# A change to a kernel

A Trainium2 kernel in Tile for eight cores. Each change is traced through the code before it is run; then its result is given, and at the end why.

## The inputs

From the reference program:

~~~python
D_MODEL = 1024
BATCH = 1
SEQ = 2048
DEPTH = 2
HGRN_HEADS = 4
HGRN_KEY = 128
HGRN_VAL = 128
HGRN_KW = HGRN_HEADS * HGRN_KEY
HGRN_VW = HGRN_HEADS * HGRN_VAL
HGRN_CHUNK = 64
POOL_WINDOWS = (2, 4, 8, 16)
POOL_GROUP = 128
POOL_WIDTH = POOL_GROUP * len(POOL_WINDOWS)
FOX_HEADS = 16
FOX_HEAD_DIM = 64
FOX_WIDTH = FOX_HEADS * FOX_HEAD_DIM
FOX_BLOCK = 128
EVEN_IN = 2 * HGRN_KW + 2 * HGRN_VW + 2 * POOL_WIDTH
EVEN_MIX = HGRN_VW + POOL_WIDTH
ODD_IN = 4 * FOX_WIDTH + FOX_HEADS
N_EVEN = (DEPTH + 1) // 2
N_ODD = DEPTH // 2
EPS = 1e-6
kernel_name = 'hybrid_hgrn2_pool_fox_adaln'
_drawn_inputs = setup_float32
def setup_float32(seed: int = 0) -> dict:
    key = jax.random.key(0)
    ks = jax.random.split(key, 16)
    nrm = jax.random.normal
    f32 = jnp.float32
    return {
        'x': nrm(ks[0], (BATCH, SEQ, D_MODEL), f32),
        'c': nrm(ks[1], (BATCH, D_MODEL), f32),
        'norm_g': 1.0 + 0.05 * nrm(ks[2], (DEPTH, D_MODEL), f32),
        'ada_w': 0.5 * D_MODEL ** -0.5 * nrm(ks[3], (DEPTH, D_MODEL, 3 * D_MODEL), f32),
        'ada_b': 0.02 * nrm(ks[4], (DEPTH, 3 * D_MODEL), f32),
        'hgrn_lb': 0.1 * nrm(ks[5], (DEPTH + 1, HGRN_KW), f32),
        'even_w_in': D_MODEL ** -0.5 * nrm(ks[6], (N_EVEN, D_MODEL, EVEN_IN), f32),
        'hgrn_onorm_g': 1.0 + 0.05 * nrm(ks[7], (N_EVEN, HGRN_VW), f32),
        'pool_w': POOL_GROUP ** -0.5 * nrm(ks[8], (N_EVEN, len(POOL_WINDOWS), POOL_GROUP, POOL_GROUP), f32),
        'pool_scale': 1.0 + 0.05 * nrm(ks[9], (N_EVEN, POOL_WIDTH), f32),
        'even_w_out': EVEN_MIX ** -0.5 * nrm(ks[10], (N_EVEN, EVEN_MIX, D_MODEL), f32),
        'odd_w_in': D_MODEL ** -0.5 * nrm(ks[11], (N_ODD, D_MODEL, ODD_IN), f32),
        'fox_b_f': jax.random.uniform(ks[12], (N_ODD, FOX_HEADS), f32, 1.0, 4.0),
        'fox_qnorm_g': 1.0 + 0.05 * nrm(ks[13], (N_ODD, FOX_HEAD_DIM), f32),
        'fox_knorm_g': 1.0 + 0.05 * nrm(ks[14], (N_ODD, FOX_HEAD_DIM), f32),
        'odd_w_out': FOX_WIDTH ** -0.5 * nrm(ks[15], (N_ODD, FOX_WIDTH, D_MODEL), f32),
    }
def setup_float32(seed=0):
    import zlib
    import numpy as np
    out = dict(_drawn_inputs(seed))
    spreads = {}
    factors = {'norm_g': 2.843,
     'ada_b': 3.086,
     'hgrn_lb': 7.319,
     'hgrn_onorm_g': 7.71,
     'pool_scale': 8.0,
     'fox_qnorm_g': 8.0,
     'fox_knorm_g': 8.0}
    for name, (base, spread) in spreads.items():
        noise = np.random.default_rng([zlib.crc32(name.encode()), seed]).standard_normal(out[name].shape)
        drawn = base * np.exp(spread * noise) if base else spread * noise
        out[name] = __import__('jax').numpy.asarray(drawn.astype(out[name].dtype))
    for name, factor in factors.items():
        out[name] = (out[name] * factor).astype(out[name].dtype)
    return out
def setup_inputs():
    return {k: jnp.asarray(v).astype(jnp.bfloat16) for k, v in setup_float32(0).items()}
~~~

## The kernel

This version passes the check below. Parts that the changes do not touch are left out, as marked.

~~~python
import numpy as np
import ml_dtypes
import concourse.bass as bass
from concourse import mybir
from concourse.kernels.custom_comms.mesh import tile_mesh_allgather_device, tile_mesh_alltoall_device
F32 = mybir.dt.float32
BF = mybir.dt.bfloat16
FP = mybir.dt.float16
U16 = mybir.dt.uint16
AF = mybir.ActivationFunctionType
ALU = mybir.AluOpType
AX = mybir.AxisListType
EPS = 1e-6
ALL = ("core_a", "core_b", "hbm")
GROUPS = [list(range(8))]
LEVELS = (64, 32, 16)
NIMG = 6
def input_shard_spec():
    return {"ada_w": (None, None, ALL), "ada_b": (None, ALL)}
def _consts():
    p = np.arange(128)[:, None]
    f = np.arange(128)[None, :]
# ... lines 23 to 36 left out
    tab = np.zeros((8, 128, 80), np.float32)
# ... lines 38 to 49 left out
def kernel(tc, ins, outs):
# ... lines 51 to 55 left out
    tab_d = nc.inline_tensor(tab_np, name="tab")
    def seq(after, before, why):
        tc.add_manual_dep(after.ins, before.ins.name,
                          mybir.DependencyInfo(mybir.DependencyClass.NoSync, mybir.DependencyReason.DATA), reason=why)
    big = []
    def big_dma(dst, src, gate=None, **kw):
        d = sp.dma_start(out=dst, in_=src, **kw)
        sync = mybir.DependencyInfo(mybir.DependencyClass.Sync, mybir.DependencyReason.DATA)
        if len(big) >= 3:
            tc.add_manual_dep(d.ins, big[-3].ins.name, sync, reason="window")
        if gate:
            tc.add_manual_dep(d.ins, gate.pop().ins.name, sync, reason="gate")
        big.append(d)
        return d
    pid = sp.partition_id()
    def lnexp(after):
        t = act.preload_act_table_set("natural_log_exp_and_others")
        if after is not None:
            seq(t, after, "table set")
        return t
    lnexp(None)
    with tc.tile_pool(name="keep", bufs=1) as keep:
        wp_cm = tc.tile_pool(name="wp", bufs=1)
        wp = wp_cm.__enter__()
        def wload(src, n=512, gate=None):
            t = wp.tile([128, 8, n], BF, name="wcol", bufs=8)
            v = src.rearrange("(k p) c -> p k c", p=128)
            for kh in range(2):
                big_dma(t[:, kh * 4:kh * 4 + 4, :], v[:, kh * 4:kh * 4 + 4, :], gate=gate)
            return t
        xa = keep.tile([128, 2, 1024], BF, name="xa")
        xh = keep.tile([16, 1024], BF, name="xh")
        x2 = ins["x"][0]
        ida = keep.tile([128, 256], U16, name="ida")
        img = keep.tile([128, NIMG * 128], U16, name="img_sb")
        tab = keep.tile([128, 80], F32, name="tab_sb")
        prm = keep.tile([64, 128], BF, name="prm")
        dve.memset(prm[:], 0.0)
        rows = {}
        r0 = 0
        def prow(eng, name, ap, n, width=128, off=0):
            nonlocal r0
            eng.dma_start(out=prm[r0:r0 + n, off:off + width], in_=ap)
            rows[name] = r0
            r0 += n
# ... lines 101 to 129 left out
        ones_b = keep.tile([128, 128], BF, name="ones_b")
        dve.memset(ones_b[:], 1.0)
        eps_t = keep.tile([128, 1], F32, name="eps_t")
        dve.memset(eps_t[:], EPS)
        prf = keep.tile([128, 64], F32, name="prf")
        modg = [keep.tile([128, 8, 3], F32, name=f"modg{l}") for l in range(2)]
        mod = keep.tile([128, 2, 24], F32, name="mod")
        gs = keep.tile([128, 2, 8], F32, name="gs")
        xT = keep.tile([128, 8, 256], BF, name="xT")
        x1T = keep.tile([128, 8, 256], F32, name="x1T")
        h1T = keep.tile([128, 8, 256], FP, name="h1T")
        xsq = keep.tile([128, 8, 256], BF, name="xsq")
        rb = keep.tile([128, 256], F32, name="rb")
        onesf = keep.tile([128, 256], BF, name="onesf")
        dve.memset(onesf[:], 1.0)
        pw = keep.tile([128, 4, 128], BF, name="pw")
        wfl = keep.tile([128, 8, 32], BF, name="wfl")
        cmask = keep.tile([128, 512], BF, name="cmask")
        dve.memset(cmask[:, 0:384], 0.0)
        dve.tensor_copy(out=cmask[:, 384:512], in_=negu)
        gbs = keep.tile([128, 1024], F32, name="gbs")
        w1 = {}
        wo0, wo1 = [], []
        def loads0(after):
            gate = [after]
            for name, off in (("q", 0), ("i", 1024), ("u", 2048), ("gb", 2560), ("ga", 1536)):
                w0[name] = wload(ins["even_w_in"][0, :, off:off + 512], gate=gate)
            big_dma(pw[:], ins["pool_w"][0].rearrange("g c d -> c g d"))
            for hf in range(2):
                wo0.append(wload(ins["even_w_out"][0, :, hf * 512:hf * 512 + 512]))
        def loads1(after):
            gate = [after]
            for d in range(2):
                big_dma(wfl[:, :, d * 16:d * 16 + 16], ins["odd_w_in"][0, :, 4096:4112].rearrange("(k p) c -> p k c", p=128), gate=gate,
                        allow_slow_non_contiguous=True)
            for name, off in (("k", 1024), ("q", 0), ("v", 2048), ("g", 3072)):
                w1[name] = [wload(ins["odd_w_in"][0, :, off + hf * 512:off + hf * 512 + 512], gate=gate) for hf in range(2)]
            for hf in range(2):
                wo1.append(wload(ins["odd_w_out"][0, :, hf * 512:hf * 512 + 512]))
        with tc.tile_pool(name="l0", bufs=1) as l0:
            hT = [l0.tile([128, 272], FP, name=f"hT{k}") for k in range(8)]
            with tc.psum_pool(name="ps0", bufs=1) as ps0, tc.tile_pool(name="xnp", bufs=1) as xnp:
                prt = ps0.tile([128, 64], BF, name="prt")
# ... lines 173 to 175 left out
                ex = keep.tile([128, 8], F32, name="ex")
# ... lines 177 to 179 left out
                cond = keep.tile([128, 8], FP, name="cond")
                dve.tensor_tensor(cond[:], cfull, ex[:], ALU.mult)
                mps = ps0.tile([128, 8], F32, name="mps")
                mmine = keep.tile([128, 2, 3], F32, name="mmine")
                def ada(l):
                    for j in range(3):
                        for k in range(8):
                            pe.matmul(mps[:, l * 3 + j:l * 3 + j + 1], adw[l][:, k, j * 128:j * 128 + 128], cond[:, k:k + 1],
                                      start=(k == 0), stop=(k == 7))
                    dve.tensor_tensor(mmine[:, l, :], mps[:, l * 3:l * 3 + 3], prf[:, rows["ada_b"] + l * 3:rows["ada_b"] + l * 3 + 3], ALU.add)
                    tile_mesh_allgather_device(tc, modg[l][:], mmine[:, l, :], "R p f -> S p R f", replica_groups=GROUPS)
                ada(0)
                ss = xnp.tile([128, 4], F32, name="ss")
                sqj = xnp.tile([128, 1024], BF, name="sqj")
# ... lines 194 to 196 left out
                xhf = xnp.tile([16, 1024], BF, name="xhf")
                dve.tensor_tensor(xhf[:], xh[:], xh[:], ALU.mult)
                dve.tensor_reduce(ss[0:16, 2:3], xhf[:], AX.X, ALU.add)
                rinv = xnp.tile([128, 4], F32, name="rinv")
                act.activation(rinv[:], ss[:], AF.Ln, scale=1.0 / 1024, bias=eps_t[:])
                act.activation(rinv[:], rinv[:], AF.Exp, scale=-0.5)
                xn = xnp.tile([128, 2, 1024], FP, name="xn")
                xnh = xnp.tile([16, 1024], FP, name="xnh")
# ... lines 205 to 207 left out
                tps = [ps0.tile([128, 1024], FP, name=f"tp{i}") for i in range(3)]
                txs = [ps0.tile([128, 1024], BF, name=f"tx{i}") for i in range(2)]
# ... lines 210 to 214 left out
                def modulation(l):
                    m = dve.tensor_copy(out=mod[:, l, :].rearrange("p (r j) -> p r j", j=3), in_=modg[l][:])
                    dve.scalar_tensor_tensor(gs[:, l, :], mod[:, l, 8:16], 1.0, prf[:, rows["norm_g"] + 8 * l:rows["norm_g"] + 8 * l + 8],
                                             ALU.add, ALU.mult)
                    return m
# ... lines 220 to 239 left out
                lmx = keep.tile([128, 4], F32, name="lmx")
                dve.tensor_tensor(lmx[:], lbp[:, 0, :], lbp[:, 1, :], ALU.max)
                dve.tensor_tensor(lmx[:], lmx[:], lbp[:, 2, :], ALU.max)
                lex = keep.tile([128, 3, 4], F32, name="lex")
# ... lines 244 to 246 left out
                lsum = keep.tile([128, 4], F32, name="lsum")
# ... lines 248 to 250 left out
                lb = keep.tile([128, 4], F32, name="lb")
                dve.tensor_tensor(lb[:], lex[:, 0, :], lsum[:], ALU.mult)
                omlb = keep.tile([128, 4], F32, name="omlb")
                dve.tensor_scalar(omlb[:], lb[:], -1.0, 1.0, ALU.mult, ALU.add)
                nomlb = keep.tile([128, 4], F32, name="nomlb")
                dve.tensor_scalar(nomlb[:], lb[:], 1.0, -1.0, ALU.mult, ALU.add)
            sf = l0.tile([128, 4, 256], F32, name="sf")
            sga = l0.tile([128, 4, 256], F32, name="sga")
            sgb = l0.tile([128, 4, 256], F32, name="sgb")
            vv = l0.tile([128, 2, 512], BF, name="vv")
            qq = l0.tile([128, 4, 256], BF, name="qq")
            uu = l0.tile([128, 4, 272], F32, name="uu")
            mixed = l0.tile([128, 8, 256], BF, name="mixed")
            psA_cm = tc.psum_pool(name="psA", bufs=1)
            psA = psA_cm.__enter__()
            def bank(tag, shape, dt=F32):
                return psA.tile(shape, dt, name="b" + tag, tag=tag, bufs=2 if tag == "C" else 3)
            def proj_fm(wt, c2, tag="B"):
                ps = bank(tag, [128, 2, 256])
                for c in range(2):
                    for k in range(8):
                        pe.matmul(ps[:, c, :], wt[:, k, (c2 * 2 + c) * 128:(c2 * 2 + c) * 128 + 128], hT[k][:, 16:272],
                                  start=(k == 0), stop=(k == 7))
                return ps
            def sigmoid(dst, src):
                act.activation(dst, src, AF.Exp, scale=-1.0)
                dve.tensor_scalar(dst, dst, 1.0e18, 1.0, ALU.min, ALU.add)
                act.activation(dst, dst, AF.Ln)
                return act.activation(dst, dst, AF.Exp, scale=-1.0)
            lf = l0.tile([128, 4, 256], F32, name="lf")
            key = l0.tile([128, 4, 256], BF, name="key")
            cum = l0.tile([128, 4, 256], F32, name="cum")
            kd = l0.tile([128, 4, 256], BF, name="kd")
            snd = l0.tile([128, 520], BF, name="snd")
# ... lines 285 to 300 left out
            ed = l0.tile([128, 4, 256], BF, name="ed", bufs=2)
# ... lines 302 to 306 left out
            kdT = l0.tile([128, 8, 128], BF, name="kdT")
# ... lines 308 to 315 left out
            rcv = l0.tile([128, 8, 520], BF, name="rcv")
            def flat(t):
                return t[:].rearrange("p h t -> p (h t)")
            dls = {}
            for hw in LEVELS:
                nb = 1024 // (2 * hw)
                dl = l0.tile([128, 4, 256], F32, name="dl", bufs=4)
# ... lines 323 to 330 left out
            db = l0.tile([128, 4, 256], F32, name="db", tag="dl", bufs=4)
# ... lines 332 to 334 left out
            SC = l0.tile([128, 8, 128], BF, name="SC")
            dve.memset(SC[:], 0.0)
            ops = [bank("C", [128, 2, 256]) for _ in range(2)]
            XS = l0.tile([128, 4, 128], BF, name="XS")
            ncm = l0.tile([128, 4], F32, name="ncm")
            dve.tensor_scalar(ncm[:], cum[:, :, 127], -1.0, None, ALU.mult)
            el = l0.tile([128, 4, 256], BF, name="el", tag="ed", bufs=2)
            xl = l0.tile([128, 4, 256], BF, name="xl", bufs=2)
# ... lines 343 to 351 left out
            for c2 in range(2):
                ps = bank("B", [128, 272])
                for k in range(8):
                    pe.matmul(ps[:], w0["u"][:, k, c2 * 128:c2 * 128 + 128], hT[k][:], start=(k == 0), stop=(k == 7))
                act.copy(uu[:, c2, :], ps[:])
            lps = [bank("A", [128, 4, 128]) for _ in range(2)]
            for hw in LEVELS:
                el = l0.tile([128, 4, 256], BF, name="el", tag="ed", bufs=2)
                act.activation(el[:], dls[hw][:], AF.Exp)
                xl = l0.tile([128, 4, 256], BF, name="xl", bufs=2)
                def v3(t):
                    return flat(t).rearrange("p (b w) -> p b w", w=2 * hw)
                dve.tensor_tensor(v3(xl)[:, :, 0:hw], v3(el)[:, :, 0:hw], v3(key)[:, :, 0:hw], ALU.mult)
                dve.tensor_tensor(v3(xl)[:, :, hw:], v3(el)[:, :, hw:], v3(qq)[:, :, hw:], ALU.mult)
                for b in range(8):
                    o = (b % 2) * 128
                    if hw == 64:
                        xb = xl[:, b // 2, o:o + 128]
                        pe.matmul(lps[b // 4][:, b % 4, :], xb, xb, start=True, stop=True, skip_group_check=True)
                    else:
                        for s in range(0, 128, 2 * hw):
                            pe.matmul(lps[b // 4][s:s + hw, b % 4, s + hw:s + 2 * hw], xl[:, b // 2, o + s:o + s + hw],
                                      xl[:, b // 2, o + s + hw:o + s + 2 * hw], start=True, stop=True, skip_group_check=True,
                                      tile_position=(0, s))
            for i2 in range(2):
                dve.copy_predicated(SC[:, i2 * 4:i2 * 4 + 4, :], lev_mask.unsqueeze(1).to_broadcast([128, 4, 128]), lps[i2][:])
            for c2 in range(2, 4):
                ps = bank("B", [128, 272])
                for k in range(8):
                    pe.matmul(ps[:], w0["u"][:, k, c2 * 128:c2 * 128 + 128], hT[k][:], start=(k == 0), stop=(k == 7))
                act.copy(uu[:, c2, :], ps[:])
            dve.tensor_scalar(uu[:, :, 0:16], uu[:, :, 0:16], tab[:, 8:9], None, ALU.mult)
            eb = l0.tile([128, 4, 256], BF, name="eb", tag="ed", bufs=2)
            act.activation(eb[:], db[:], AF.Exp)
            xq = l0.tile([128, 4, 256], BF, name="xq")
            dve.tensor_tensor(xq[:], eb[:], qq[:], ALU.mult)
            en = l0.tile([128, 4, 256], BF, name="en", tag="ed", bufs=2)
            act.activation(en[:], db[:], AF.Exp, scale=-1.0)
            xk = l0.tile([128, 4, 256], BF, name="xk")
            dve.tensor_tensor(xk[:], en[:], key[:], ALU.mult)
            lps = [bank("A", [128, 4, 128]) for _ in range(2)]
            for b in range(8):
# ... lines 394 to 397 left out
            def gate(nm, sg, prm_name):
                for c2 in range(2):
                    ps = proj_fm(w0[nm], c2)
                    sigmoid(sg[:, c2 * 2:c2 * 2 + 2, :], ps[:])
                    for c in range(2):
                        h = c2 * 2 + c
                        dve.scalar_tensor_tensor(sg[:, h, :], ps[:, c, :], prf[:, rows[prm_name] + h:rows[prm_name] + h + 1],
                                                 sg[:, h, :], ALU.mult, ALU.mult)
            gate("gb", sgb, "pscale")
            pl = l0.tile([128, 4, 256], BF, name="pl")
            cur = uu
            for gi, w in enumerate((2, 4, 8, 16)):
                nx = l0.tile([128, 4, 272], F32, name="nx", tag="dl", bufs=4)
                d = w // 2
                pool_e.tensor_tensor(nx[:, gi:, w - 1:], cur[:, gi:, w - 1:], cur[:, gi:, w - 1 - d:272 - d], ALU.add)
                dve.tensor_tensor(nx[:, gi, 16:32], nx[:, gi, 16:32], tab[:, 16 + 16 * gi:32 + 16 * gi], ALU.mult)
                dve.scalar_tensor_tensor(pl[:, gi, :], nx[:, gi, 16:], 1.0 / w, uu[:, gi, 16:], ALU.mult, ALU.subtract)
                cur = nx
            with tc.high_priority():
                qe = l0.tile([128, 4, 256], BF, name="qe")
                ec = l0.tile([128, 4, 256], BF, name="ec", tag="ed", bufs=2)
                act.activation(ec[:], cum[:], AF.Exp)
                dve.tensor_tensor(qe[:], ec[:], qq[:], ALU.mult)
                Lm = l0.tile([128, 8, 4], F32, name="Lm")
                lm_i = dve.tensor_tensor(Lm[:], rcv[:, :, 512:516], rcv[:, :, 516:520], ALU.add)
                loads1(lm_i)
                dve.tensor_tensor(Lm[:], Lm[:], tab[:, 0:8].unsqueeze(2).to_broadcast([128, 8, 4]), ALU.mult)
                W = l0.tile([128, 8, 4], F32, name="W")
                dve.memset(W[:], 0.0)
                for j in range(5, -1, -1):
                    dve.tensor_tensor(W[:, j, :], W[:, j + 1, :], Lm[:, j + 1, :], ALU.add)
                act.activation(W[:], W[:], AF.Exp)
                dve.tensor_tensor(W[:, 0:7, :], W[:, 0:7, :], tab[:, 0:7].unsqueeze(2).to_broadcast([128, 7, 4]), ALU.mult)
                Sb = l0.tile([128, 4, 128], BF, name="Sb")
                Sps = bank("B", [128, 4, 128])
                for h in range(4):
                    hv = slice(h * 128, h * 128 + 128)
                    Wd = l0.tile([128, 7, 128], BF, name="Wd", bufs=2)
                    for j in range(7):
                        dve.tensor_scalar(Wd[:, j, :], ident_b, W[:, j, h:h + 1], None, ALU.mult)
                        pe.matmul(Sps[:, h, :], Wd[:, j, :], rcv[:, j, hv], start=(j == 0), stop=(j == 6))
                    act.copy(Sb[:, h, :], Sps[:, h, :])
# ... lines 440 to 447 left out
            for g2 in range(2):
# ... lines 449 to 451 left out
                dve.tensor_tensor(mixed[:, 4 + g2 * 2:6 + g2 * 2, :], ps[:], sgb[:, g2 * 2:g2 * 2 + 2, :], ALU.mult)
            pso = [bank("B" if i < 3 else "A", [128, 2, 256]) for i in range(4)]
            def outp(kk, first):
                for j in range(8):
                    for n_, k in enumerate(kk):
                        pe.matmul(pso[j // 2][:, j % 2, :], wo0[j // 4][:, k, (j % 4) * 128:(j % 4) * 128 + 128], mixed[:, k, :],
                                  start=(first and n_ == 0 and j % 2 == 0), stop=(not first and n_ == len(kk) - 1), skip_group_check=True)
                    if not first:
                        dve.scalar_tensor_tensor(x1T[:, j, :], pso[j // 2][:, j % 2, :], mod[:, 0, 16 + j:17 + j], xT[:, j, :], ALU.mult, ALU.add)
            outp(range(4, 8), True)
            osq = l0.tile([128, 4, 256], BF, name="osq")
            orr = l0.tile([128, 4, 256], F32, name="orr", tag="dl", bufs=4)
            for c2 in range(2):
                cs = slice(c2 * 2, c2 * 2 + 2)
                nps = bank("A", [128, 2, 256])
                act.activation(osq[:, cs, :], ops[c2][:], AF.Square)
                pe.matmul(nps[:], ones_b[:], osq[:, cs, :], start=True, stop=True)
                act.activation(orr[:, cs, :], nps[:], AF.Ln, scale=1.0 / 128, bias=eps_t[:])
                act.activation(orr[:, cs, :], orr[:, cs, :], AF.Exp, scale=-0.5)
                dve.tensor_tensor(sga[:, cs, :], sga[:, cs, :], orr[:, cs, :], ALU.mult)
                dve.tensor_tensor(mixed[:, cs, :], ops[c2][:], sga[:, cs, :], ALU.mult)
            outp(range(0, 4), False)
        l1_cm = tc.tile_pool(name="l1", bufs=1, reuse_waits="tile")
        l1 = l1_cm.__enter__()
        x1h = l1.tile([128, 8, 256], FP, name="x1h")
        KS = l1.tile([64, 8, 2, 256], FP, name="KS")
        QS = l1.tile([64, 8, 2, 256], FP, name="QS")
        VS = l1.tile([128, 8, 2, 2, 66], BF, name="VS")
        KK = l1.tile([97, 8, 2, 256], FP, name="KK")
        QQ = l1.tile([97, 8, 2, 256], FP, name="QQ")
        VA = l1.tile([128, 8, 2, 2, 66], BF, name="VA")
        sg1 = l1.tile([128, 8, 256], BF, name="sg1")
        with tc.tile_pool(name="l1t", bufs=1, reuse_waits="tile") as lt:
            nps = bank("C", [128, 256])
            for j in range(8):
                act.activation(xsq[:, j, :], x1T[:, j, :], AF.Square)
                pe.matmul(nps[:], ones_b[:], xsq[:, j, :], start=(j == 0), stop=(j == 7))
            act.activation(rb[:], nps[:], AF.Ln, scale=1.0 / 1024, bias=eps_t[:])
            act.activation(rb[:], rb[:], AF.Exp, scale=-0.5)
            for j in range(8):
                tmp = lt.tile([128, 256], F32, name="tmp", bufs=3)
                dve.tensor_tensor(tmp[:], x1T[:, j, :], rb[:], ALU.mult)
                h1_i = act.activation(h1T[:, j, :], tmp[:], AF.Identity, scale=gs[:, 1, j:j + 1], bias=mod[:, 1, j:j + 1])
            P = slice(64, 96)
            fps = bank("C", [128, 256])
# ... lines 497 to 499 left out
            with tc.high_priority():
                az = lt.tile([128, 256], F32, name="az")
                mz = lt.tile([128, 256], F32, name="mz")
                act.activation(az[P, :], fps[P, :], AF.Abs, bias=bf_c)
                act.activation(az[P, :], az[P, :], AF.Exp, scale=-1.0)
                act.activation(az[P, :], az[P, :], AF.Ln, bias=1.0)
                dve.tensor_scalar(mz[P, :], fps[P, :], bf_c, 0.0, ALU.add, ALU.min)
                dve.tensor_tensor(mz[P, :], mz[P, :], az[P, :], ALU.subtract)
                cf = lt.tile([128, 256], F32, name="cf")
                dve.tensor_tensor_scan(cf[P, :], onesf[P, :], mz[P, :], 0.0, ALU.mult, ALU.add)
                tot = lt.tile([128, 2], F32, name="tot")
                dve.memset(tot[:], 0.0)
                dve.tensor_copy(out=tot[P, 0:1], in_=cf[P, 255:256])
                totg = lt.tile([128, 8, 2], F32, name="totg")
                tile_mesh_allgather_device(tc, totg[:], tot[:], "R p f -> S p R f", replica_groups=GROUPS)
                tm = lt.tile([128, 8], F32, name="tm")
                dve.tensor_tensor(tm[P, :], totg[P, :, 0], tab[P, 0:8], ALU.mult)
                offs = lt.tile([128, 1], F32, name="offs")
                dve.tensor_reduce(offs[P, :], tm[P, :], AX.X, ALU.add)
                ncf = lt.tile([128, 256], F32, name="ncf")
                dve.tensor_scalar(ncf[P, :], cf[P, :], offs[P, :], -1.0 / 16, ALU.add, ALU.mult)
                nhi = lt.tile([128, 256], FP, name="nhi")
                dve.tensor_copy(out=nhi[P, :], in_=ncf[P, :])
                dve.tensor_scalar(ncf[P, :], ncf[P, :], tab[P, 10:11], None, ALU.mult)
                nsd = lt.tile([128, 256], FP, name="nsd")
                dve.scalar_tensor_tensor(nsd[P, :], nhi[P, :], tab[P, 9:10], ncf[P, :], ALU.mult, ALU.add)
                for h in range(2):
                    tile_mesh_allgather_device(tc, KK[P, :, h, :], nsd[P, :], "R p f -> S p R f", replica_groups=GROUPS)
            for h in range(2):
                dve.tensor_scalar(QQ[P, :, h, :], onesf[P, :].unsqueeze(1).to_broadcast([32, 8, 256]), tab[P, 11 + h:12 + h], None, ALU.mult)
            pool_e.memset(KK[96:97, :, :, :], -16.0)
            pool_e.memset(VS[:, :, :, :, 64:66], 1.0)
            pool_e.tensor_copy(out=x1h[:], in_=x1T[:])
            def qk(wt, dst, gname, gscale):
                gcol = lt.tile([128, 1], F32, name="gcol", bufs=2)
                dve.tensor_scalar(gcol[:], prf[:, rows[gname]:rows[gname] + 1], gscale, None, ALU.mult)
                for c2 in range(4):
                    ps = bank("B", [128, 2, 256])
                    for c in range(2):
                        for k in range(8):
                            pe.matmul(ps[:, c, :], wt[c2 // 2][:, k, (c2 % 2 * 2 + c) * 128:(c2 % 2 * 2 + c) * 128 + 128], h1T[:, k, :],
                                      start=(k == 0), stop=(k == 7))
                    sq = lt.tile([128, 2, 256], BF, name="sq", bufs=2)
                    act.activation(sq[:], ps[:], AF.Square)
                    ns = bank("A", [128, 2, 256])
                    pe.matmul(ns[:], blk1, sq[:], start=True, stop=True)
                    ri = lt.tile([128, 2, 256], F32, name="ri", bufs=2)
                    act.activation(ri[:], ns[:], AF.Ln, scale=1.0 / 64, bias=eps_t[:])
                    li = act.activation(ri[:], ri[:], AF.Exp, scale=-0.5)
                    for hh in range(2):
                        s = slice(hh * 64, hh * 64 + 64)
                        dve.scalar_tensor_tensor(dst[0:64, c2 * 2:c2 * 2 + 2, hh, :], ps[s], gcol[s], ri[s], ALU.mult, ALU.mult)
                return li
            qk(w1["k"], KS, "kg", 1.0)
            tile_mesh_alltoall_device(tc, KK[0:64].rearrange("p c h t -> p c (h t)"), KS[:].rearrange("p c h t -> p c (h t)"), replica_groups=GROUPS)
            qk(w1["q"], QS, "qg", 0.125)
            tile_mesh_alltoall_device(tc, QQ[0:64].rearrange("p c h t -> p c (h t)"), QS[:].rearrange("p c h t -> p c (h t)"), replica_groups=GROUPS)
            for a in range(2):
                for hf in range(2):
                    ps = bank("B", [128, 512])
                    for k in range(8):
                        pe.matmul(ps[:], h1T[:, k, a * 128:a * 128 + 128], w1["v"][hf][:, k, :],
                                  start=(k == 0), stop=(k == 7))
                    act.copy(VS[:, hf * 4:hf * 4 + 4, a, :, 0:64], ps[:].rearrange("p (c h d) -> p c h d", d=64, h=2))
            tile_mesh_alltoall_device(tc, VA[:].rearrange("p c a h d -> p c (a h d)"), VS[:].rearrange("p c a h d -> p c (a h d)"), replica_groups=GROUPS)
            dg = lt.tile([128, 8, 128], FP, name="dg")
            onesh = lt.tile([128, 128], FP, name="onesh")
            dve.memset(onesh[:], 1.0)
            for hf in range(2):
                gb = bank("C", [128, 512])
                for j in range(4):
                    d_i = dve.tensor_scalar(dg[:, hf * 4 + j, :], ident_h, mod[:, 1, 16 + hf * 4 + j:17 + hf * 4 + j], None, ALU.mult)
                    tc.add_manual_dep(d_i.ins, h1_i.ins.name, mybir.DependencyInfo(mybir.DependencyClass.Sync, mybir.DependencyReason.DATA),
                                      reason="after the norm")
                    pe.matmul(gb[:, j * 128:j * 128 + 128], onesh[:], dg[:, hf * 4 + j, :], start=True, stop=True)
                act.copy(gbs[:, hf * 512:hf * 512 + 512], gb[:])
        with tc.tile_pool(name="att", bufs=1, reuse_waits="tile") as at:
            OT = [at.tile([128, 8, 128], BF, name=f"OT{p}") for p in range(2)]
            OR = [at.tile([128, 8, 128], BF, name=f"OR{p}") for p in range(2)]
            def ktok(h, lo, n, np_):
                if n <= 256 - lo % 256:
                    return KK[0:np_, lo // 256, h, lo % 256:lo % 256 + n]
                return KK[0:np_, lo // 256:(lo + n) // 256, h, :]
            wg = [t[:].bitcast(FP) for t in wo1]
            sgs = [(0, 0), (0, 1), (0, 2), (0, 3), (1, 3), (1, 2), (1, 1), (1, 0)]
            NS = len(sgs)
            mxs, mhs, Os, PTs, Ons = {}, {}, {}, {}, {}
            def p1_chunks(n):
                p, s_ = sgs[n]
                return [(n, b, c, h, min(512, (4 * s_ + p + 2 * b + 1) * 128 - c * 512))
                        for b in range(2) for c in range((4 * s_ + p + 2 * b) // 4 + 1) for h in range(2)]
            def emit_p1(n, b, c, h, w):
                p, s_ = sgs[n]
                i0 = 4 * s_ + p
                if n not in mxs:
                    mxs[n] = at.tile([128, 2, 2, 4], F32, name="mx", bufs=3)
                    if i0 // 4 != (i0 + 2) // 4:
                        dve.memset(mxs[n][:], -1.0e30)
                mx = mxs[n]
                i = i0 + 2 * b
                S = bank("A", [128, 512])
                q_l = QQ[0:96, i // 2, h, p * 128:p * 128 + 128]
                parts = [(0, 256), (256, 128)] if w == 384 else [(0, w)]
                for si, (a0, wd) in enumerate(parts):
                    pe.matmul(S[:, a0:a0 + wd], q_l, ktok(h, c * 512 + a0, wd, 96), start=(si == 0), stop=True, skip_group_check=True)
                if c == i // 4:
                    sj = at.tile([128, 512], BF, name="sj", bufs=2)
                    dve.tensor_tensor_reduce(out=sj[:, 0:w], in0=S[:, 0:w], in1=cmask[:, 512 - w:512], scale=1.0,
                                             scalar=-1.0e30, op0=ALU.add, op1=ALU.max, accum_out=mx[:, b, h, c:c + 1])
                else:
                    dve.tensor_reduce(mx[:, b, h, c:c + 1], S[:, 0:w], AX.X, ALU.max)
            def emit_m(n):
                p, s_ = sgs[n]
                mc = at.tile([128, 2, 2], F32, name="mc", bufs=2)
                dve.tensor_reduce(mc[:], mxs[n][:, :, :, 0:(4 * s_ + p + 2) // 4 + 1], AX.X, ALU.max)
                mhs[n] = at.tile([128, 2, 2], FP, name="mh", bufs=3)
                dve.tensor_scalar(mhs[n][:], mc[:], 1.0 / 16, None, ALU.mult)
            def emit_R(n):
                p, s_ = sgs[n]
                R = bank("B", [128, 2, 2, 128])
                for h in range(2):
                    for b in range(2):
                        pe.matmul(R[96:97, h, b, :], mhs[n][:, b, h:h + 1], ident_h, start=(h == 0 and b == 0), stop=True, tile_position=(0, 96),
                                  skip_group_check=True)
                act.copy(QQ[96:97, 2 * s_:2 * s_ + 2, :, p * 128:p * 128 + 128].rearrange("o r h t -> o h r t"), R[96:97])
            def emit_ST(n, j):
                p, s_ = sgs[n]
                i0 = 4 * s_ + p
                ST = bank("B", [128, 512])
                PT = at.tile([128, 512], BF, name="PT", bufs=6)
                lst = []
                if j <= i0:
                    for h in range(2):
                        pe.matmul(ST[:, h * 256:h * 256 + 256], ktok(h, j * 128, 128, 97), QQ[0:97, 2 * s_:2 * s_ + 2, h, p * 128:p * 128 + 128],
                                  start=(h == 0), stop=True, skip_group_check=True)
                        if j == i0:
                            pe.matmul(ST[:, h * 256:h * 256 + 128], id256, negl, start=False, stop=True, skip_group_check=True)
                        for b in range(2):
                            lst.append((j, b, h, slice(h * 256 + b * 128, h * 256 + b * 128 + 128)))
                else:
                    for jj in range(2):
                        for h in range(2):
                            o = (jj * 2 + h) * 128
                            pe.matmul(ST[:, o:o + 128], ktok(h, (j + jj) * 128, 128, 97), QQ[0:97, 2 * s_ + 1, h, p * 128:p * 128 + 128],
                                      start=(jj == 0 and h == 0), stop=True, skip_group_check=True)
                            if jj == 1:
                                pe.matmul(ST[:, o:o + 128], id256, negl, start=False, stop=True, skip_group_check=True)
                            lst.append((j + jj, 1, h, slice(o, o + 128)))
                e = act.activation(PT[:], ST[:], AF.Exp)
                if n == 1 and j == 0:
                    for hf in range(2):
                        for k in range(8):
                            g = pool_e.tensor_tensor(wg[hf][:, k, :], wo1[hf][:, k, :], gbs[:, hf * 512:hf * 512 + 512], ALU.mult)
                            tc.add_manual_dep(g.ins, e.ins.name, mybir.DependencyInfo(mybir.DependencyClass.Sync, mybir.DependencyReason.DATA),
                                              reason="after the exchanges")
                PTs[n, j] = (PT, lst)
            def emit_PV(n, j):
                if n not in Os:
                    Os[n] = bank("C", [128, 2, 2, 65])
                PT, lst = PTs[n, j]
                for (jk, b, h, sl) in lst:
                    pe.matmul(Os[n][:, b, h, :], PT[:, sl], VA[:, jk // 2, jk % 2, h, 0:65], start=(jk == 0 and b == 0 and h == 0),
                              stop=True, skip_group_check=True)
            def emit_N(n):
                O = Os[n]
                rec = at.tile([128, 2, 2, 1], F32, name="rec", bufs=2)
                dve.reciprocal(rec[:], O[:, :, :, 64:65])
                Ons[n] = at.tile([128, 2, 2, 64], BF, name="On", bufs=2)
                dve.tensor_tensor(Ons[n][:], O[:, :, :, 0:64], rec[:].to_broadcast([128, 2, 2, 64]), ALU.mult)
            def emit_T(n):
                p, s_ = sgs[n]
                T = bank("B", [128, 2, 128], BF)
                for b in range(2):
                    pe.transpose(T[:, b, :], Ons[n][:, b, :, :].rearrange("p h d -> p (h d)"), ident_b)
                act.copy(OT[p][:, 2 * s_:2 * s_ + 2, :], T[:])
            def tail_send(p):
                tile_mesh_alltoall_device(tc, OR[p][:], OT[p][:], replica_groups=GROUPS)
            ogs = {}
            def tail_og(p):
                ogs[p] = at.tile([128, 8, 128], BF, name="og", bufs=2)
                dve.tensor_tensor(ogs[p][:], OR[p][:], sg1[:, :, p * 128:p * 128 + 128], ALU.mult)
            def tail_Y(p, hf):
                Y = bank("B", [128, 512])
                for j in range(4):
                    pe.matmul(Y[:, j * 128:j * 128 + 128], x1h[:, hf * 4 + j, p * 128:p * 128 + 128], ident_h,
                              start=(j == 0), stop=False, skip_group_check=True)
                for k in range(8):
                    pe.matmul(Y[:], ogs[p][:, k, :], wg[hf][:, k, :], start=False, stop=(k == 7), skip_group_check=True)
                fin = at.tile([128, 512], BF, name="fin", bufs=2)
                act.copy(fin[:], Y[:])
                full = wp.tile([128, 8, 512], BF, name="full", tag="wcol", bufs=8)
                tile_mesh_allgather_device(tc, full[:], fin[:], "R p f -> S p R f", replica_groups=GROUPS)
                sp.dma_start(out=out[0].rearrange("(r a p) f -> a p r f", p=128, a=2)[p, :, :, hf * 512:hf * 512 + 512], in_=full[:])
            def emit_G(c2):
                ps = bank("B", [128, 2, 256])
                for c in range(2):
                    for k in range(8):
                        pe.matmul(ps[:, c, :], w1["g"][c2 // 2][:, k, (c2 % 2 * 2 + c) * 128:(c2 % 2 * 2 + c) * 128 + 128], h1T[:, k, :],
                                  start=(k == 0), stop=(k == 7))
                graw = at.tile([128, 2, 256], FP, name="graw", bufs=2)
                act.copy(graw[:], ps[:])
                sgt = at.tile([128, 2, 256], F32, name="sgt", bufs=2)
                sigmoid(sgt[:], graw[:])
                dve.tensor_tensor(sg1[:, c2 * 2:c2 * 2 + 2, :], graw[:], sgt[:], ALU.mult)
            LAT = 0.2
            t_pe = t_dve = t_act = 0.0
            s_free = [0.0] * 3
            st_free = [0.0] * 3
            chunks = [ch for n in range(NS) for ch in p1_chunks(n)]
            left1 = [len(p1_chunks(n)) for n in range(NS)]
            sts = [(n, j) for n in range(NS) for j in range(4 * sgs[n][1] + sgs[n][0] + 2)]
            left2 = [4 * s_ + p + 2 for p, s_ in sgs]
            m_done, r_done, on_done, exp_done = {}, {}, {}, {}
            pvs, todo_R, todo_T, todo_Y = [], [], [], []
            todo_G = [0, 1, 2, 3]
            while chunks or sts or pvs or todo_R or todo_T or todo_Y or todo_G:
                cand = []
                if todo_T:
                    cand.append((max(on_done[todo_T[0]] + LAT, min(st_free)), 0, "T"))
                if todo_R:
                    cand.append((max(m_done[todo_R[0]] + LAT, min(st_free)), 1, "R"))
                if sts and sts[0][0] in r_done and len(pvs) < 5:
                    cand.append((max(r_done[sts[0][0]] + LAT, min(st_free)), 2, "ST"))
                if chunks:
                    cand.append((min(s_free), 3, "P1"))
                if pvs:
                    cand.append((exp_done[pvs[0]] + LAT, 4, "PV"))
                if todo_Y:
                    cand.append((max(todo_Y[0][0], min(st_free)), 2.5, "Y"))
                if todo_G:
                    cand.append((min(st_free), 6, "G"))
                _, _, kind = min((max(c[0], t_pe), c[1], c[2]) for c in cand)
                start = max(t_pe, [c[0] for c in cand if c[2] == kind][0])
                if kind == "T":
                    n = todo_T.pop(0)
                    emit_T(n)
                    t_pe = start + 0.12
                    t_act = max(t_act, t_pe + LAT) + 0.27
                    st_free[st_free.index(min(st_free))] = t_act + LAT
                    if n == 3:
                        tail_send(0)
                        tail_og(0)
                        todo_Y += [(t_act + 5.0, 0), (t_act + 7.5, 1)]
                elif kind == "R":
                    n = todo_R.pop(0)
                    emit_R(n)
                    t_pe = start + 0.25
                    t_act = max(t_act, t_pe + LAT) + 0.48
                    st_free[st_free.index(min(st_free))] = t_act + LAT
                    r_done[n] = t_act
                elif kind == "ST":
                    n, j = sts.pop(0)
                    emit_ST(n, j)
                    t_pe = start + 0.24
                    t_act = max(t_act, t_pe + LAT) + 0.48
                    st_free[st_free.index(min(st_free))] = t_act + LAT
                    exp_done[n, j] = t_act
                    pvs.append((n, j))
                elif kind == "P1":
                    ch = chunks.pop(0)
                    emit_p1(*ch)
                    t_pe = start + 0.24 * ch[4] / 512
                    t_dve = max(t_dve, t_pe + LAT) + 0.06 + 0.54 * ch[4] / 512
                    s_free[s_free.index(min(s_free))] = t_dve + LAT
                    n = ch[0]
                    left1[n] -= 1
                    if left1[n] == 0:
                        emit_m(n)
                        t_dve += 0.35
                        m_done[n] = t_dve
                        todo_R.append(n)
                elif kind == "G":
                    emit_G(todo_G.pop(0))
                    t_pe = start + 2.1
                    t_act = max(t_act, t_pe + LAT) + 2.0
                    st_free[st_free.index(min(st_free))] = t_act - 1.5 + LAT
                elif kind == "PV":
                    n, j = pvs.pop(0)
                    emit_PV(n, j)
                    t_pe = start + 0.13
                    left2[n] -= 1
                    if left2[n] == 0:
                        emit_N(n)
                        t_dve = max(t_dve, t_pe + LAT) + 0.6
                        on_done[n] = t_dve
                        todo_T.append(n)
                else:
                    _, hf = todo_Y.pop(0)
                    tail_Y(0, hf)
                    t_pe = start + 2.2
                    t_act = max(t_act, t_pe + LAT) + 0.48
                    st_free[st_free.index(min(st_free))] = t_act + LAT
            tail_send(1)
            tail_og(1)
            for hf in range(2):
                tail_Y(1, hf)
        psA_cm.__exit__(None, None, None)
        l1_cm.__exit__(None, None, None)
        wp_cm.__exit__(None, None, None)
~~~

## The check

Each version is built for the chip and then run in the instruction-level simulator with its race detector on. The run must end, and the outputs must be finite and agree with the reference within bounds. A version can fail by a data race, a semaphore race, a deadlock, NaN or inf, wrong values, a read of memory that it has not written, or a refusal by the build. The simulator fills memory that was never written with NaN and refuses most reads of bytes that still belong to an earlier tile. Tile gives a tile its slot at its first write; tiles of one tag take their slots in the order in which the code first writes them, while other ready work may be reordered; a deadlock over slots is found when the kernel is built. The race detector takes semaphore waits and drains, with what follows from them, as order. Queue order serves between TensorE's matmuls and transposes, except in the row-tile case below; on another engine it does not order a compute instruction's write after an earlier compute instruction's read, whatever the distance. It also counts as data races, when nothing orders them, two engines on one PSUM bank and 32-partition quadrant, reads included; two matmuls from different row tiles of one tiling mode into one bank and quadrant; and two Pool instructions in which different Q7 cores both read or both write the same 16 partitions, the cores being counted from each operand's start partition. A wait on an engine's compute instruction covers its earlier compute instructions. Most reads of SBUF or PSUM bytes last written under another tensor's name are refused, padding included.

## Change 1, to the kernel above

~~~diff
--- before.py
+++ after.py
@@ -522,7 +522,7 @@
                 dve.tensor_copy(out=nhi[P, :], in_=ncf[P, :])
                 dve.tensor_scalar(ncf[P, :], ncf[P, :], tab[P, 10:11], None, ALU.mult)
                 nsd = lt.tile([128, 256], FP, name="nsd")
-                dve.scalar_tensor_tensor(nsd[P, :], nhi[P, :], tab[P, 9:10], ncf[P, :], ALU.mult, ALU.add)
+                ns_i = dve.scalar_tensor_tensor(nsd[P, :], nhi[P, :], tab[P, 9:10], ncf[P, :], ALU.mult, ALU.add)
                 for h in range(2):
                     tile_mesh_allgather_device(tc, KK[P, :, h, :], nsd[P, :], "R p f -> S p R f", replica_groups=GROUPS)
             for h in range(2):
@@ -548,7 +548,9 @@
                     li = act.activation(ri[:], ri[:], AF.Exp, scale=-0.5)
                     for hh in range(2):
                         s = slice(hh * 64, hh * 64 + 64)
-                        dve.scalar_tensor_tensor(dst[0:64, c2 * 2:c2 * 2 + 2, hh, :], ps[s], gcol[s], ri[s], ALU.mult, ALU.mult)
+                        kq_i = dve.scalar_tensor_tensor(dst[0:64, c2 * 2:c2 * 2 + 2, hh, :], ps[s], gcol[s], ri[s], ALU.mult, ALU.mult)
+                        if c2 == 1 and hh == 0 and gname == "kg":
+                            seq(kq_i, ns_i, "forget gates first")
                 return li
             qk(w1["k"], KS, "kg", 1.0)
             tile_mesh_alltoall_device(tc, KK[0:64].rearrange("p c h t -> p c (h t)"), KS[:].rearrange("p c h t -> p c (h t)"), replica_groups=GROUPS)
@@ -699,8 +701,11 @@
                 graw = at.tile([128, 2, 256], FP, name="graw", bufs=2)
                 act.copy(graw[:], ps[:])
                 sgt = at.tile([128, 2, 256], F32, name="sgt", bufs=2)
-                sigmoid(sgt[:], graw[:])
-                dve.tensor_tensor(sg1[:, c2 * 2:c2 * 2 + 2, :], graw[:], sgt[:], ALU.mult)
+                return [(0, lambda: act.activation(sgt[:], graw[:], AF.Exp, scale=-1.0)),
+                        (1, lambda: dve.tensor_scalar(sgt[:], sgt[:], 1.0e18, 1.0, ALU.min, ALU.add)),
+                        (0, lambda: act.activation(sgt[:], sgt[:], AF.Ln)),
+                        (0, lambda: act.activation(sgt[:], sgt[:], AF.Exp, scale=-1.0)),
+                        (1, lambda: dve.tensor_tensor(sg1[:, c2 * 2:c2 * 2 + 2, :], graw[:], sgt[:], ALU.mult))]
             LAT = 0.2
             t_pe = t_dve = t_act = 0.0
             s_free = [0.0] * 3
@@ -712,7 +717,23 @@
             m_done, r_done, on_done, exp_done = {}, {}, {}, {}
             pvs, todo_R, todo_T, todo_Y = [], [], [], []
             todo_G = [0, 1, 2, 3]
-            while chunks or sts or pvs or todo_R or todo_T or todo_Y or todo_G:
+            later = []
+            ms = tc.manual_schedule(engines={mybir.EngineType.PE, mybir.EngineType.Activation, mybir.EngineType.DVE})
+            ms.__enter__()
+            while chunks or sts or pvs or todo_R or todo_T or todo_Y or todo_G or later:
+                later.sort(key=lambda e: e[0])
+                while later and (later[0][0] <= max(t_pe, min(t_act, t_dve)) or not (chunks or sts or pvs or todo_R or todo_T or todo_Y or todo_G)):
+                    t0, eng, fn, nxt = later.pop(0)
+                    if eng == 0:
+                        t_act = max(t_act, t0) + 0.5
+                        done = t_act
+                    else:
+                        t_dve = max(t_dve, t0) + 0.5
+                        done = t_dve
+                    fn()
+                    if nxt:
+                        later.append((done + LAT, nxt[0][0], nxt[0][1], nxt[1:]))
+                        later.sort(key=lambda e: e[0])
                 cand = []
                 if todo_T:
                     cand.append((max(on_done[todo_T[0]] + LAT, min(st_free)), 0, "T"))
@@ -728,37 +749,39 @@
                     cand.append((max(todo_Y[0][0], min(st_free)), 2.5, "Y"))
                 if todo_G:
                     cand.append((min(st_free), 6, "G"))
+                if not cand:
+                    continue
                 _, _, kind = min((max(c[0], t_pe), c[1], c[2]) for c in cand)
                 start = max(t_pe, [c[0] for c in cand if c[2] == kind][0])
+                def st_slot(cost):
+                    global_t = max(t_act, t_pe + LAT) + cost
+                    st_free[st_free.index(min(st_free))] = global_t + LAT
+                    return global_t
                 if kind == "T":
                     n = todo_T.pop(0)
                     emit_T(n)
-                    t_pe = start + 0.12
-                    t_act = max(t_act, t_pe + LAT) + 0.27
-                    st_free[st_free.index(min(st_free))] = t_act + LAT
+                    t_pe = start + 0.13
+                    t_act = st_slot(0.27)
                     if n == 3:
                         tail_send(0)
-                        tail_og(0)
-                        todo_Y += [(t_act + 5.0, 0), (t_act + 7.5, 1)]
+                        todo_Y += [(t_act + 4.5, 0), (t_act + 4.5, 1)]
                 elif kind == "R":
                     n = todo_R.pop(0)
                     emit_R(n)
-                    t_pe = start + 0.25
-                    t_act = max(t_act, t_pe + LAT) + 0.48
-                    st_free[st_free.index(min(st_free))] = t_act + LAT
+                    t_pe = start + 0.27
+                    t_act = st_slot(0.48)
                     r_done[n] = t_act
                 elif kind == "ST":
                     n, j = sts.pop(0)
                     emit_ST(n, j)
-                    t_pe = start + 0.24
-                    t_act = max(t_act, t_pe + LAT) + 0.48
-                    st_free[st_free.index(min(st_free))] = t_act + LAT
+                    t_pe = start + 0.27
+                    t_act = st_slot(0.48)
                     exp_done[n, j] = t_act
                     pvs.append((n, j))
                 elif kind == "P1":
                     ch = chunks.pop(0)
                     emit_p1(*ch)
-                    t_pe = start + 0.24 * ch[4] / 512
+                    t_pe = start + 0.263 * ch[4] / 512
                     t_dve = max(t_dve, t_pe + LAT) + 0.06 + 0.54 * ch[4] / 512
                     s_free[s_free.index(min(s_free))] = t_dve + LAT
                     n = ch[0]
@@ -769,26 +792,30 @@
                         m_done[n] = t_dve
                         todo_R.append(n)
                 elif kind == "G":
-                    emit_G(todo_G.pop(0))
+                    stages = emit_G(todo_G.pop(0))
                     t_pe = start + 2.1
-                    t_act = max(t_act, t_pe + LAT) + 2.0
-                    st_free[st_free.index(min(st_free))] = t_act - 1.5 + LAT
+                    t_act = st_slot(0.48)
+                    later.append((t_act, stages[0][0], stages[0][1], stages[1:]))
                 elif kind == "PV":
                     n, j = pvs.pop(0)
                     emit_PV(n, j)
-                    t_pe = start + 0.13
+                    t_pe = start + 0.14
                     left2[n] -= 1
                     if left2[n] == 0:
-                        emit_N(n)
                         t_dve = max(t_dve, t_pe + LAT) + 0.6
                         on_done[n] = t_dve
+                        emit_N(n)
                         todo_T.append(n)
                 else:
                     _, hf = todo_Y.pop(0)
+                    if hf == 0:
+                        tail_og(0)
+                        t_dve = t_dve + 0.6
+                        start = max(start, t_dve + LAT)
                     tail_Y(0, hf)
-                    t_pe = start + 2.2
-                    t_act = max(t_act, t_pe + LAT) + 0.48
-                    st_free[st_free.index(min(st_free))] = t_act + LAT
+                    t_pe = start + 2.4
+                    t_act = st_slot(0.48)
+            ms.__exit__(None, None, None)
             tail_send(1)
             tail_og(1)
             for hf in range(2):
~~~

### Trace

1. Hunks in order.
 - Hunk 1 names the DVE write of `nsd[P, :]` `ns_i`; no operand changes.
 - Hunk 2 names the K/Q normalising write `kq_i`, and for `c2 == 1`, `hh == 0`, `"kg"` adds a NoSync edge after `ns_i`.
 - Hunk 3 makes `emit_G` return five deferred closures over `graw`, `sgt` (tags with `bufs=2`) and `sg1`.
 - Hunk 4 opens `tc.manual_schedule` for PE, Activation and DVE, adds the list `later` and drains it at each loop top.
 - Hunk 5 adds `if not cand: continue` and `st_slot`, alters modelled times, and moves `tail_og(0)` from the T branch.
 - Hunk 6 makes the G branch queue its stages, emits `tail_og(0)` before `tail_Y(0, 0)`, and closes the manual schedule before the second tail.

2. Hunk 1 and 2: can the new edge close a cycle? `ns_i` needs `nhi`, `ncf`, `offs`, `totg`, and so the allgather of `tot`. `tot` comes from `cf`, `mz` and `fps`. Nothing printed in that chain reads `KS` or a result of `qk`; the `fps` matmuls themselves are left out. `kq_i` follows in program order on the same engine, DVE. The held-up `ps` of tag B and `ri` wait for `kq_i`, and none of these feeds `ns_i`. The edge only delays; no cycle appears.

3. Hunk 3: do the closures bind the right tiles? `graw`, `sgt` and `c2` are locals of one `emit_G` call, so each call's lambdas keep their own. The arithmetic is the old `sigmoid` body plus the product. Values are unchanged if every stage is traced.

4. Hunk 3 again: what is the lifetime of `graw`? `act.copy(graw[:], ps[:])` is the first write and runs inside `emit_G`. The last reader is stage 5, `dve.tensor_tensor(sg1[...], graw[:], sgt[:], ALU.mult)`, which needs stage 4, an ACT Exp. With `bufs=2` the third copy needs stage 5 of the first G to be done. Question: is the third G traced before stages 4 and 5 of the first? Under `manual_schedule` with Activation named, the ACT order is taken as the traced order. The loop must therefore be run by hand.

5. First trips. Chunks for n=0 have widths 128, 128, 384, 384; for n=1 they are 512, 512, 128, 128, 512, 512, 384, 384.
 - P1 (128): t_pe 0.066, t_dve 0.461, s_free[0] 0.661.
 - P1 (128): t_pe 0.132, t_dve 0.656, s_free[1] 0.856.
 - P1 (384): t_pe 0.329, t_dve 1.121, s_free[2] 1.321.
 - Now P1 is ready at 0.661 and G at 0.329, so G0 goes: t_pe 2.429, t_act 2.629+0.48 = 3.109, st_free[0] 3.309. `later` = [3.109 G0 stage 1].
 - The drain asks 3.109 <= max(2.429, 1.121): no. P1 (384) ties G and wins on rank 3: t_pe 2.626, t_dve 3.291, then 3.641 after `emit_m`; `todo_R` = [0], s_free[0] 3.491.

6. Middle trips.
 - Drain: 3.109 <= max(2.626, min(3.109, 3.641)) holds. Stage 1 of G0 is traced; t_act 3.609; stage 2 due 3.809.
 - P1 (512): t_pe 2.889, t_dve 4.241, s_free[1] 4.441. P1 (512): t_pe 3.152, t_dve 4.841, s_free[2] 5.041.
 - Drain: 3.809 <= 3.609 fails. P1 would be at 3.491, G at 3.152: G1 goes. t_pe 5.252, t_act 5.932, st_free[1] 6.132; G1 stage 1 is due 5.932.
 - Drain: 3.809 <= 5.252: G0 stage 2 is traced, t_dve 5.341, stage 3 due 5.541; 5.541 <= 5.341 fails.
 - R wins at 5.252 by rank 1: t_pe 5.522, t_act 6.412, st_free[2] 6.612, r_done[0] 6.412.
 - 5.541 <= 5.522 fails. P1 (128): t_pe 5.588, t_dve 5.983, s_free[0] 6.183.

7. The deciding trips.
 - Drain: 5.541 <= 5.588: G0 stage 3 (Ln), t_act 6.912, stage 4 due 7.112. Then 5.932 <= 5.983: G1 stage 1, t_act 7.412, its stage 2 due 7.612. 7.112 fails.
 - P1 (128): t_pe 5.654, t_dve 6.178, s_free[1] 6.378. P1 (512): t_pe 5.917, t_dve 6.778, s_free[2] 6.978.
 - Drain: 7.112 <= max(5.917, 6.778) fails. Candidates: ST 6.612, P1 6.183, G max(3.309, 5.917) = 5.917. G2 goes.
 So the third `act.copy(graw[:], ps[:])` is traced while stage 4 (ACT Exp) and stage 5 (DVE product) of G0 are still in `later`.

8. Follow it. G2's copy needs a `graw` slot. G0's slot is free only after G0's stage 5; G1's is further behind, at stage 2. G0's stage 5 needs G0's stage 4, which stands after G2's copy in the ACT order. ACT may not pass the copy under the manual order. The copy waits for DVE, DVE waits for ACT's later Exp: a cycle over slots. The margin is wide, since G2 is traced at 5.917 and stage 4 is due at 7.112, so rounding does not decide it. Without a fixed ACT order the ready Exp could run ahead; the `engines={...Activation...}` argument removes that freedom.

9. Is `sgt` a second cycle? Its first write is stage 1, so G2's `sgt` is requested later than its copy; it adds nothing ahead of step 8.

10. Hunk 5: does `tail_og(0)` read all of `sg1`? It is traced when Y is chosen, after T of n=3. G's are taken within the early chunks and their stages are drained against `t_pe`, well before n=3 ends. The drain's second condition empties `later`, and `if not cand: continue` then returns to the loop's test, so the loop ends. The moved `tail_og(0)` still stands before the `tail_Y(0, hf)` that reads `ogs[0]`, and after `tail_send(0)`, which writes `OR[0]`.

11. `st_slot` assigns only a list element and returns a number, so no scoping error arises. `emit_N` still precedes the T that reads `Ons`.

12. Weighing. The slot cycle over `graw` is reached on the one trace order that the Python loop produces, and it is met while building, before any value is compared. The new edge and the moved gate product hold up. The forecast is a deadlock that the build finds.

Verdict before the run: it deadlocks (chance of passing: 6 in 100).

### Result

The version deadlocked.

~~~text
concourse.bass_interp.DeadlockException: Deadlock detected!
Tile graw_1571 (needed by I-1572, InstTensorCopy from kernel.py::702) is waiting for a slot of tag 'graw' (without tag= or offset=, a tile's tag is its name) of pool 'att' (bufs=2); all of that tag's slots are held by graw_1494, graw_1531.
Tile bB_1614 (needed by I-1615, InstMatmult from kernel.py::699) is waiting for a slot of tag 'B' of pool 'psA' (bufs=3); all of that tag's slots are held by bB_1554, bB_1576, bB_1583.
If the tiles on a line above must be live at the same time, raise bufs= for their tag or give some of them another tag.
Core 0, ins I-1574, InstActivation from kernel.py::707 deadlocked waiting for instruction I-1572, InstTensorCopy from kernel.py::702 to start in instruction I-1574
Core 0, ins I-1582, InstActivation from kernel.py::650 deadlocked waiting for instruction I-1574, InstActivation from kernel.py::707 to start in instruction I-1582
Core 0, ins I-1591, InstActivation from kernel.py::650 deadlocked waiting for instruction I-1582, InstActivation from kernel.py::650 to start in instruction I-1591
Core 0, ins I-1592, InstActivation from kernel.py::706 deadlocked waiting for instruction I-1591, InstActivation from kernel.py::650 to start in instruction I-1592
Core 0, ins I-1596, InstActivation from kernel.py::704 deadlocked waiting for instruction I-1572, InstTensorCopy from kernel.py::702 to complete in instruction I-1596
Core 0, ins I-1596, InstActivation from kernel.py::704 deadlocked waiting for instruction I-1592, InstActivation from kernel.py::706 to start in instruction I-1596
Core 0, ins I-1597, InstTensorTensor from kernel.py::708 deadlocked waiting for instruction I-1574, InstActivation from kernel.py::707 to complete in instruction I-1597
Core 0, ins I-1602, InstCustomDveAnt from kernel.py::609 deadlocked waiting for instruction I-1597, InstTensorTensor from kernel.py::708 to start in instruction I-1602
[cut]
~~~

## Trying a fix

Step 8 found it: `graw_1571` is the third copy; `graw_1494` and `graw_1531` hold both slots, and I-1574, the first gate's last Exp, waits for I-1572. `sgt`, also `bufs=2`, would cycle next. Four deferred gates need four slots of each tag; the traced order then stays.

~~~diff
--- before.py
+++ after.py
@@ -699,7 +699,7 @@
                         pe.matmul(ps[:, c, :], w1["g"][c2 // 2][:, k, (c2 % 2 * 2 + c) * 128:(c2 % 2 * 2 + c) * 128 + 128], h1T[:, k, :],
                                   start=(k == 0), stop=(k == 7))
-                graw = at.tile([128, 2, 256], FP, name="graw", bufs=2)
+                graw = at.tile([128, 2, 256], FP, name="graw", bufs=4)
                 act.copy(graw[:], ps[:])
-                sgt = at.tile([128, 2, 256], F32, name="sgt", bufs=2)
+                sgt = at.tile([128, 2, 256], F32, name="sgt", bufs=4)
                 return [(0, lambda: act.activation(sgt[:], graw[:], AF.Exp, scale=-1.0)),
                         (1, lambda: dve.tensor_scalar(sgt[:], sgt[:], 1.0e18, 1.0, ALU.min, ALU.add)),
~~~

Only four gates exist, so no `graw` or `sgt` ever waits for a slot. The pool `att` grows by 6 KiB per partition; `l1` with `att` then comes to about 84 KiB, below the about 94 KiB printed for `l0`, which fits in the same place. The tag B line should go with the first one. The remaining risk is another hazard of the manual order that the first deadlock hid. Chance of passing: 85 in 100.

The patched version passed the check.

The run confirms that wider tags let the build finish; the patched version was not run on a chip. The patch cures the fault and adds no order, at 6 KiB per partition. "need four slots of each tag" is false by the modelled times: the fourth copy follows the first product, so three `graw` slots suffice. "would cycle next" is false too: the third gate's first Exp (8.697) and the first product (9.397) leave `later` in one drain, so `sgt` could keep two.

## Why change 1 failed

Under `tc.manual_schedule` Activation keeps the written order, so an instruction that a slot's release waits for must not stand behind the request for that slot on the same engine. Here the release is the DVE product, and the Exp that it waits for stands behind the third copy. The code and the message decide this rule: the message has one ACT instruction waiting for the earlier one to start. The stuck tag `B` line is a consequence: the patch left that tag as it was and passed.

In the earlier passing kernel `emit_G` issued all its stages at once, with no manual order, so each release preceded the next request.

On a chip. The build stops while the instructions are being ordered, so no program exists and nothing reaches a chip.

The trace in hindsight. Steps 7 and 8 decided it, with the right cause, and step 9 holds by the recount.

Step 10 is false in "their stages are drained against `t_pe`": the test uses `max(t_pe, min(t_act, t_dve))`, and in step 6 the 3.109 stage passes through `t_act`, with `t_pe` at 2.626. Its claim that all stages finish well before n=3 was not traced; the patched version keeps that order and passed.

Step 8 assumed that the manual order binds Activation; the message settles that. Step 2 rested partly on left-out `fps` lines. The trace named no second fault.

To carry over. When a helper's later stages are deferred under a fixed engine order, count how many chains can be open at once against `bufs`, tag by tag, and check that neither a tile's last reader nor anything it waits for has to wait, through any engine's fixed order, for the request that reuses its slot. A last reader on another engine may be issued after the request, as with `sgt` here, if nothing it needs stands behind the request.
